# A change to a kernel

A Trainium2 kernel in raw Bass. Each change is traced through the code before it is run; then its result is given, and at the end why.

## The inputs

From the reference program:

~~~python
D_MODEL = 1024
BATCH = 1
SEQ = 512
DEPTH = 1
DEC_BATCH = 8
DEC_SEQ = 16
PAST_LEN = 512
CHUNK = 64
N_MEM = 256
EPS = 1e-6
GDN_HEADS = 4
GDN_DK = 128
GDN_DV = 128
GDN_CONV = 4
GDN_QK = GDN_HEADS * GDN_DK
GDN_V = GDN_HEADS * GDN_DV
GDN_CONV_DIM = 2 * GDN_QK + GDN_V
SC_DIM = 256
SC_GROUPS = 4
SC_CONV = 3
SB_HEADS = 4
SB_DH = 64
SB_W = SB_HEADS * SB_DH
SB_BLOCK = 128
D_MIX = GDN_V + SC_DIM + SB_W
IN_SIZES = (GDN_QK, GDN_QK, GDN_V, GDN_V, GDN_HEADS, GDN_HEADS,
            SC_DIM, SC_DIM, SC_DIM, SB_W, SB_W, SB_W)
D_IN = 2 * GDN_QK + 2 * GDN_V + 2 * GDN_HEADS + 3 * SC_DIM + 3 * SB_W
MEM_HEADS = 4
MEM_DH = 128
MEM_W = MEM_HEADS * MEM_DH
D_FF = 2816
FFN_CONV = 3
kernel_name = "hybrid_streaming_encoder_step"
F32 = jnp.float32
~~~

The reference program's inputs, by name, type and shape:

~~~text
x_prompt: float32 [1, 512, 1024]
x_sample: float32 [8, 16, 1024]
mem_prompt: float32 [1, 256, 1024]
state_gdn: float32 [1, 8, 4, 128, 128]
cache_gdn_conv: float32 [1, 8, 3, 1536]
cache_sc_conv: float32 [1, 8, 2, 256]
cache_sb_k: float32 [1, 8, 512, 4, 64]
cache_sb_v: float32 [1, 8, 512, 4, 64]
cache_mem_k: float32 [1, 8, 256, 4, 128]
cache_mem_v: float32 [1, 8, 256, 4, 128]
cache_ffn_conv: float32 [1, 8, 2, 2816]
norm_mix_g: float32 [1, 1024]
w_in: float32 [1, 1024, 3592]
gdn_conv_w: float32 [1, 4, 1536]
gdn_A_log: float32 [1, 4]
gdn_dt_bias: float32 [1, 4]
gdn_norm_g: float32 [1, 128]
sc_conv_w: float32 [1, 3, 256]
sc_norm_g: float32 [1, 256]
sb_norm_g: float32 [1, 256]
w_mix_out: float32 [1, 1024, 1024]
norm_mem_g: float32 [1, 1024]
mem_in_norm_g: float32 [1, 1024]
w_mq: float32 [1, 1024, 512]
w_mk: float32 [1, 1024, 512]
w_mv: float32 [1, 1024, 512]
mq_norm_g: float32 [1, 128]
mk_norm_g: float32 [1, 128]
w_mo: float32 [1, 512, 1024]
norm_ffn_g: float32 [1, 1024]
w_gate: float32 [1, 1024, 2816]
w_up: float32 [1, 1024, 2816]
ffn_conv_w: float32 [1, 3, 2816]
w_down: float32 [1, 2816, 1024]
~~~

## The kernel

This version passes the check below. Parts that the changes do not touch are left out, as marked.

~~~python
import concourse.bass as bass
from concourse import mybir
from contextlib import ExitStack
import math
F32 = mybir.dt.float32
F32R = mybir.dt.float32r
ALU = mybir.AluOpType
ACT = mybir.ActivationFunctionType
AX = mybir.AxisListType
P = 128
D_MODEL, SEQ, DEC_BATCH, DEC_SEQ, PAST_LEN = 1024, 512, 8, 16, 512
KD = D_MODEL // P
TOK = SEQ + DEC_BATCH * DEC_SEQ
PT = SEQ // P
# ... lines 15 to 17 left out
HEADS, DK = 4, 128
GDN_DIM = 3 * HEADS * DK
SC_DIM, SB_W, SB_DH = 256, 256, 64
# ... lines 21 to 29 left out
BLK = 2048
LEVELS = 7
# ... lines 32 to 34 left out
SAMPLE_LEVELS = 4
# ... lines 36 to 43 left out
EARLY = 1152
ARENA = 16512
R0 = ARENA
R1 = R0 + NT * D_MODEL * 4
R2 = R1 + 2 * KD * TOK * 4
RF = R2 + 5 * BLK * 4
# ... lines 50 to 53 left out
TILE = 2048
# ... lines 55 to 61 left out
def hybrid_step(nc, A, O):
    ctx = ExitStack()
    with ctx:
        at_r5 = [R5]
        def at(name, shape, offset, dt=F32):
            return nc.alloc_sbuf_tensor_at(name, shape, dt, offset=offset)
# ... lines 68 to 76 left out
        def spread(ap, axis, shape):
            return ap.unsqueeze(axis).to_broadcast(shape)
        xres = at("xres", [P, NT, D_MODEL], R0)
        mhi = at("mhi", [P, KD, N_MEM], EARLY, F32R)
        memT = at("memT", [P, KD, N_MEM], RF)
        mlo = at("mlo", [P, KD, N_MEM], RF, F32R)
        scr = [at(f"scr{n}", [P, HEADS, P], R0 + 2048 * n) for n in range(10)]
# ... lines 84 to 86 left out
        hhi = at("hhi", [P, KD, TOK], R1, F32R)
        hlo = at("hlo", [P, KD, TOK], R1 + KD * TOK * 4, F32R)
        junk_mk = at("junk_mk", [P, HEADS, P], R3)
        SLOT = (EARLY, EARLY + 4096, EARLY + 8192, MEMV - 4096, RF, RF + 4096,
# ... lines 91 to 95 left out
        XT = [at(f"XT{n}", [P, HEADS, P], EARLY + TILE * n) for n in range(NT)]
        qkD = [at(f"qkD{n}", [P, HEADS, P], EARLY + TILE * (NT + n) if n < 2 else RF + TILE * (n - 2)) for n in range(NT)]
        LT = [at(f"LT{n}", [P, HEADS, P], R5 + TILE * n) for n in range(NT)]
        BT = TILE // 2
        XTb = [at(f"XTb{n}", [P, HEADS, BLOCK], R0 + TILE * (1, 1, 3, 3, 5)[n] + BT * (n % 2)) for n in range(NT)]
        Xb = [at(f"Xb{n}", [P, HEADS, BLOCK], MEMV - 4096 + BT * n if n < PT else R0 + TILE * 5 + BT) for n in range(NT)]
        lmb = [at(f"lmb{n}", [P, HEADS, BLOCK], MEMV + BT * n if n < PT else CQ + BT * (n - PT)) for n in range(LM_RING)]
        stS = at("stS", [P, DEC_BATCH, HEADS, P], R1 + 20480)
        stP = [at(f"stP{n}", [P, HEADS, P], R1 + 20480 + 16384 + 2048 * n) for n in range(2)]
        mkraw = [at(f"mkraw{n}", [P, 2, 512], R1 + 12288 + 4096 * n if n < 7 else EARLY) for n in range(DEC_BATCH)]
# ... lines 106 to 112 stand in the diff
        rG = [at(f"rG{n}", [P, TOK], KT + TOK * 4 * n) for n in range(2)]
        mxhi = at("mxhi", [P, KD, TOK], R3 + 4 * TOK * 4, F32R)
        mxlo = at("mxlo", [P, KD, TOK], R1, F32R)
        sqA = [at(f"sqA{n}", [P, TOK], EARLY + 2560 * n if n < 4 else RF + 2560 * (n - 4) if n < 7 else SLOT[3]) for n in range(8)]
        sumrow = at("sumrow", [P, TOK], EARLY + 4 * 2560)
        qdiag = [at(f"qdiag{n}", [P, HEADS, P], EARLY + TILE * n) for n in range(2)]
# ... lines 119 to 125 left out
        qkvz = at("qkvz", [P, 16, TOK], R3)
        cq = at("cq", [P, 2, TOK], CQ)
        cq_odd = [at(f"cq_odd{n}", [P, SEQ], o) for n, o in enumerate((R0 + 18016, R3 + 38912))]
# ... lines 129 to 150 left out
        pz = [at(f"pz{n}", [P, HEADS, 2, P], RF + 2 * TILE * n) for n in range(2)]
# ... lines 152 to 157 left out
        v1, v2, v3 = [at(f"v{n + 1}", [P, HALF], (RF + 3 * TILE, R0 + 12288, R0 + 13568)[n]) for n in range(3)]
# ... lines 159 to 163 left out
        w8pad = at("w8pad", [P, KD, 32], MEMV)
        memkT = keep("memkT", [P, HEADS, N_MEM])
        assert at_r5[0] == MEMV
        memv = keep("memv", [P, 2, 512])
# ... lines 168 to 175 stand in the diff
        ones = keep("ones", [P, P])
        uptri = keep("uptri", [P, P])
        up16 = keep("up16", [P, P])
        same16 = keep("same16", [P, P])
        same64 = keep("same64", [P, P])
        lmask = keep("lmask", [P, LEVELS, P])
        at_ones = at_r5[0] - (5 + LEVELS) * P * 4
        T_AT = {"gate": (R0, R0 + 6144), "up": (RF, at_ones)}
# ... lines 184 to 189 left out
        xq = {(0, 0): at("xq11", [P, half_block, HALF], RF), (0, 1): at("xq12", [P, half_block, HALF], at_ones),
# ... lines 191 to 211 left out
        beta = keep("beta", [P, NT, HEADS])
# ... lines 213 to 219 left out
        kdec = keep("kdec", [P, NT, HEADS])
        bege = keep("bege", [P, NT, HEADS])
# ... lines 222 to 230 left out
        bank = [ctx.enter_context(nc.psum_tensor(f"bank{b}", [P, 512], F32)) for b in range(8)]
        bank_full = [sem(f"bank_full{b}") for b in range(8)]
        bank_free = [sem(f"bank_free{b}") for b in range(8)]
        w_loaded = [sem(f"w_loaded{n}") for n in range(3)]
        s = {n: sem(n) for n in (
            "eps_ready", "ident_ready", "consts", "small_loaded", "gains_loaded", "w_first", "w_first_lo", *[f"x_loaded{n}" for n in range(X_PARTS)], "ones_ready", "xhi_ready", "xlo_ready", "sqx_ready", "sqs_ready", "rx_ready",
# ... lines 237 to 243 stand in the diff
            "alo_ready", "out_sb", "out_mk", "out_mv", "out_rows", "out_frows", "out_pstate", "out_sstate",
            "quarters", "s_raw", "s_hi", "s_lo", *[f"t{n}_{k}" for n in ("raw", "hi", "lo") for k in ("gate", "up")],
            "rows_kept", "rows_back", "tap_ready", "out_y", "dve_chain", "act_chain", "pool_chain")}
        def flat(t):
            return t[:, :, :].rearrange("p a b -> p (a b)")
        def quad(b):
            return bank[b][:, :].rearrange("p (a b) -> p a b", a=4)
        def eighths(b):
            return bank[b][:, :].rearrange("p (a b) -> p a b", a=8)
        def conv_s(t):
            return t[:, PAD + SEQ:PAD + SEQ + DEC_BATCH * (PAD + DEC_SEQ)].rearrange("p (b t) -> p b t", b=DEC_BATCH)
        def apart(t, n):
            return t.rearrange("p a (b c t) -> p a b c t", b=DEC_BATCH // 2, c=2)[:, :, :, n, :]
# ... lines 257 to 261 left out
        def last_level(i):
            return LEVELS - 2 if i < PT else SAMPLE_LEVELS - 1
        def half64(g):
            return slice(BLOCK * g, BLOCK * g + BLOCK)
# ... lines 266 to 269 left out
        def mixed(f):
            return qkvz[:, f, :] if f < 4 else yb[:, f - 4, :] if f < 6 else yc[:, f - 6, :]
# ... lines 272 to 274 left out
        use = {}
        rings = {"all": tuple(range(8)), "main": (0, 1, 2, 3, 4, 5), "long": (6, 7), "bulk": (0, 1, 2), "woven": (3, 4, 5), "few": (0, 1), "cq": (5, 7, 0, 1), "out": (0, 1, 2, 3, 4), "sums": (5, 6, 7), "tail": (5, 6, 7, 0, 1, 2, 3, 4), "gdn": (2, 3, 4, 5, 6, 7)}
        ring_at = {name: 0 for name in rings}
        ring = ["main"]
        ksteps = [0]
        ends = {}
        def filled(eng, key):
            b, n = use[key]
            eng.wait_ge(bank_full[b], n)
            return b
        def evacuated(eng, key):
            b, n = use[key]
            eng.wait_ge(bank_free[b], n)
# ... lines 288 to 342 left out
        GN = (4, 5, 6, 7, 0, 1, 2, 3)
# ... lines 344 to 359 left out
        def _(pe):
            T = nc.tensor
            def take(key, long=False, at=None):
                at = "long" if long else at or ring[0]
                b = rings[at][ring_at[at] % len(rings[at])]
                ring_at[at] += 1
                turns[b] += 1
                use[key] = (b, turns[b])
                if turns[b] > 1:
                    pe.wait_ge(bank_free[b], turns[b] - 1)
                return b
            def done(ins, key):
                ins.then_inc(bank_full[use[key][0]], 1)
# ... lines 373 to 460 left out
            def rows_tiles(name, half, blks, left, ts):
# ... lines 462 to 464 left out
                for i in blks:
# ... lines 466 to 468 left out
                    for b, t in zip(bs, ts):
                        tt = slice(t * P, (t + 1) * P)
# ... lines 471 to 550 left out
            def values(n):
# ... lines 552 to 560 left out
                for b2 in range(2):
                    pe.wait_ge(s[f"v_cache_loaded{2 * x + b2}"], 16)
                for j in range(5):
                    for g in range(4):
                        b2, hp = divmod(g, 2)
# ... lines 566 to 691 left out
            def key_products(i):
                tt = slice(i * P, (i + 1) * P)
                for name, f0 in (("kk", 4), ("qk", 0)):
                    b = take((name, i))
                    for h in range(HEADS):
                        ins = T.matmul(bank[b][:, h * P:(h + 1) * P], qkvz[:, 4 + h, tt], qkvz[:, f0 + h, tt],
# ... lines 698 to 718 left out
            def level_products(n):
                y = dx = None
                if n < len(LM_ORDER):
                    l, i = LM_ORDER[n]
                    pe.wait_ge(s["lm_ready"], n + 1)
                    pe.wait_ge(s["xb_ready"], n + 1)
                    y = packed(take(("Y", l, i)))
                if n >= LAG:
                    l2, i2 = LM_ORDER[n - LAG]
                    evacuated(pe, ("Y", l2, i2))
                    dx = packed(take(("dX", l2, i2)))
                for h in range(HEADS):
# ... lines 731 to 736 left out
                    if dx is not None:
# ... lines 738 to 740 left out
                        if h == HEADS - 1:
                            done(last_dx, ("dX", l2, i2))
            def turn_vk(i):
                tt = slice(i * P, (i + 1) * P)
                for name, f0 in (("Vt", 8), ("Kt", 4)):
                    b = take((name, i))
                    for h in range(HEADS):
                        ins = T.transpose(bank[b][:, h * P:(h + 1) * P], qkvz[:, f0 + h, tt], ident[:, :])
                    done(ins, (name, i))
# ... lines 750 to 753 left out
            turn_vk(PT)
            fill()
            upper, lower = half64(0), half64(1)
            for i in range(PT):
                evacuated(pe, ("dX", LEVELS - 2, i))
                b = take(("X", LEVELS - 2, i))
                for h in range(HEADS):
                    ins = T.transpose(packed(b)[upper, h, :], XT[i][upper, h, upper], ident[upper, upper])
                done(ins, ("X", LEVELS - 2, i))
            turn_vk(0)
            for i in range(PT):
                evacuated(pe, ("X", LEVELS - 2, i))
                b = take(("Y", LEVELS - 1, i))
                for h in range(HEADS):
                    ins = T.matmul(packed(b)[lower, h, :], LT[i][upper, h, lower], Xb[i][upper, h, :], start=True, stop=True)
                done(ins, ("Y", LEVELS - 1, i))
            for i in range(PT):
                evacuated(pe, ("Y", LEVELS - 1, i))
                b = take(("dX", LEVELS - 1, i))
# ... lines 773 to 786 stand in the diff
                    b = take(("gn", n, h), at="main" if n < 4 else "sums")
                    done(T.matmul(bank[b][:, 0:HALF], (ones if GN[n] < 4 else same64)[:, :],
                                  sqG[n % 2][:, h * HALF:(h + 1) * HALF], start=True, stop=True), ("gn", n, h))
            def by_sample(b, h, left):
                for b2 in range(2):
# ... lines 792 to 819 stand in the diff
                b = take(("oT", 0))
                for h in range(HEADS):
                    ins = T.transpose(bank[b][:, h * P:(h + 1) * P], smp_o[:, h, :], ident[:, :])
                done(ins, ("oT", 0))
            def sample_states(h):
# ... lines 825 to 884 stand in the diff
            ring[0] = "out"
            left_y = lambda h, k: (mxhi[:, GN[k], :], mxlo[:, GN[k], :])
            down("out", 0, B_OUT[0], left_y, NT, ready_y)
            ring[0] = "tail"
# ... lines 889 to 894 left out
            def memory_rows(name, blks, part, bs, behind=lambda kk: None):
                lo_cut(pe, blks[part])
                wh, wl = wv(whi, blks[part]), wv(wlo, blks[part])
                for kk in range(4):
                    k = 4 * part + kk
                    for t in range(2):
                        o, tt = bank[bs[t]][:, :], slice(t * P, (t + 1) * P)
                        T.matmul(o, mhi[:, k, tt], wh[:, kk, :], start=(k == 0), stop=False)
                        T.matmul(o, mhi[:, k, tt], wl[:, kk, :], start=False, stop=False)
                        ins = T.matmul(o, mlo[:, k, tt], wh[:, kk, :], start=False, stop=(k == KD - 1))
# ... lines 905 to 1002 left out
            def sample_values():
# ... lines 1004 to 1006 left out
                for h in range(HEADS):
                    for nb in range(2):
                        for b2 in range(2):
                            for p in range(DEC_BATCH // 2):
                                bt, r = 2 * p + b2, slice(32 * p, 32 * p + 32)
                                if h == 0 and nb == 0:
                                    pe.wait_ge(s[f"v_cache_loaded{bt}"], 32)
# ... lines 1014 to 1063 left out
            def seven(kind, j):
# ... lines 1065 to 1074 left out
                def w_part(k, c):
                    return corner(wh, k, c), corner(wl, k, c)
# ... lines 1077 to 1106 left out
        def _(sp):
# ... lines 1108 to 1127 left out
            def load_v(bt):
                D(vraw[bt][:, :, :], A["cache_sb_v"][bt].rearrange("(j p) c -> p j c", p=P)).then_inc(s[f"v_cache_loaded{bt}"], 16)
# ... lines 1130 to 1164 left out
            for bt in range(DEC_BATCH):
                D(stS[:, bt, :, :], A["state_gdn"][bt].rearrange("h k v -> k h v")).then_inc(s["st_loaded"], 16)
# ... lines 1167 to 1171 left out
            D(O["p_gdn_state"].rearrange("h k v -> k h v"), stP[(PT - 1) % 2][:, :, :]).then_inc(s["out_pstate"], 16)
# ... lines 1173 to 1195 left out
            def load_mem_v(bt):
                D(mkraw[bt][:, :, :], A["cache_mem_v"][bt].rearrange("(j p) c -> p j c", p=P))\
                    .then_inc(s[f"v_cache_loaded{bt}"], 16)
# ... lines 1199 to 1237 left out
        def _(pool):
# ... lines 1239 to 1259 left out
            G.tensor_tensor(add4[:, :], add4[:, :], ident[:, 96:104], ALU.add).then_inc(s["add4_ready"], 1)
# ... lines 1261 to 1294 left out
            for l in range(1, LEVELS):
# ... lines 1296 to 1302 left out
            for l in range(LEVELS):
                up = lmask[:, l + 1, :] if l < LEVELS - 1 else uptri[:, :]
                link(G.tensor_tensor(lmask[:, l, :], up, lmask[:, l, :], ALU.subtract))
            link(G.tensor_copy(lmask[lower, 0:LEVELS - 1, upper], lmask[lower, 0:LEVELS - 1, lower]))
# ... lines 1307 to 1309 left out
            for q in range(1, 8):
                link(G.tensor_tensor(newi[:, 0:16], newi[:, 0:16], newi[:, 16 * q:16 * q + 16], ALU.add))
            link(G.tensor_copy(newm[0:64, 96:112], newi[0:64, 0:16]))
            link(G.tensor_copy(newm[64:P, 112:128], newi[64:P, 0:16]))
            G.tensor_scalar(newi[:, :], newm[:, :], -1.0, 1.0, ALU.mult, ALU.add).then_inc(s["consts"], 1)
# ... lines 1315 to 1321 left out
            def decays(i):
                pool.wait_ge(s["dt_ready"], i + 1)
                if i >= 2:
                    pool.wait_ge(s["lt_ready"], i - 1)
                G.tensor_tensor(scr[8 + i % 2][:, :, :], scr[4 + i % 2][:, :, :],
                                spread(tri(i)[:, :], 1, [P, HEADS, P]), ALU.mult).then_inc(s["dtu_ready"], 1)
            def level_mask(n):
# ... lines 1329 to 1331 left out
                G.tensor_tensor(lmb[n % LM_RING][:, :, :], LTb[i][:, :, :], spread(lmask[:, l, upper], 1, [P, HEADS, BLOCK]),
                                ALU.mult).then_inc(s["lm_ready"], 1)
            def beta_source(i):
                if i >= 2:
                    filled(pool, ("brow", i - 2))
                G.tensor_tensor(rsrc[i % 2][1][:, :, :], spread(ident[:, :], 1, [P, HEADS, P]),
                                spread(ratio[:, i, :], 2, [P, HEADS, P]), ALU.mult).then_inc(s["beta_src"], 1)
# ... lines 1339 to 1343 left out
            for i in range(NT):
# ... lines 1345 to 1350 left out
                pool.wait_ge(s["lb_ready"], i + 1)
                link(G.tensor_tensor(XTb[i][:, :, :], LTb[i][:, :, :], spread(lmask[:, 0, upper], 1, [P, HEADS, BLOCK]), ALU.mult))
                G.tensor_tensor(XTb[i][:, :, :], spread(bident[:, :], 1, [P, HEADS, BLOCK]), XTb[i][:, :, :], ALU.subtract)\
                    .then_inc(s["xt0_ready"], 1)
# ... lines 1355 to 1358 left out
            for n in range(PT + 2, len(LM_ORDER)):
                level_mask(n)
                if n == 15:
                    for j in range(NT):
# ... lines 1363 to 1369 stand in the diff
            evacuated(pool, ("vn", PT))
            for h in range(HEADS):
                if h >= 2:
                    filled(pool, ("dSs", h - 2, 1))
                G.tensor_tensor(vmask[h % 2][:, :, :], spread(smp_vn[:, h, :], 1, [P, DEC_BATCH, P]),
                                spread(own8[:, :], 2, [P, DEC_BATCH, P]), ALU.mult).then_inc(s["vm_ready"], 1)
# ... lines 1376 to 1388 left out
            for k in range(2):
                G.tensor_tensor(xq[0, k][:, :, :], quarter(hhi, 0, k).bitcast(F32), quarter(hlo, 0, k).bitcast(F32), ALU.add)\
# ... lines 1391 to 1406 left out
        def _(act_e):
# ... lines 1408 to 1414 left out
            def cut_hi(i):
# ... lines 1416 to 1418 left out
                elif i >= 2:
# ... lines 1420 to 1427 left out
            def rstd(col, n=1, width=D_MODEL, sem="rstd_ready"):
                link(V(stat[:, 1, col:col + n], stat[:, 0, col:col + n], ACT.Ln, bias=epsc[:, :], scale=1.0 / width))
                V(stat[:, 2, col:col + n], stat[:, 1, col:col + n], ACT.Exp, scale=-0.5).then_inc(s[sem], 1)
# ... lines 1431 to 1438 left out
            def token_hi(p):
                e.wait_ge(s[f"x_loaded{p}"], 16)
                for k in (2 * p, 2 * p + 1):
                    V(xhi[:, k, :], xT[:, k, :], ACT.Copy, scale=gains[:, 0, k:k + 1]).then_inc(s["xhi_ready"], 1)
# ... lines 1443 to 1458 left out
            for h in range(2):
                b = filled(e, ("rx", h))
                ins = V(rx[:, h * HALF:(h + 1) * HALF], bank[b][:, 0:HALF], ACT.Ln, bias=epsc[:, :], scale=1.0 / D_MODEL)
                ins.then_inc(bank_free[b], 1)
            evacuated(e, ("rx", 1))
            V(rx[:, :], rx[:, :], ACT.Exp, scale=-0.5).then_inc(s["rx_ready"], 1)
# ... lines 1465 to 1470 left out
            for t in range(NT):
                b = filled(e, ("ck", 0, t))
                V(ckv[:, t, :], bank[b][:, :], ACT.Copy, scale=rcol[:, t:t + 1]).then_inc(bank_free[b], 1)
# ... lines 1474 to 1479 left out
            def gate(ct):
                e.wait_ge(s["conv_done"], ct + 3)
                V(cb[ct % 2][:, PAD:PAD + TOK], qkvz[:, ct, :], ACT.Sigmoid).then_inc(s["sig_ready"], 1)
# ... lines 1483 to 1494 left out
            def square(c):
# ... lines 1496 to 1498 left out
                V(sqA[c][:, :], qkvz[:, c, :], ACT.Square).then_inc(s["sq_ready"], 1)
            scale = SB_DH ** -0.5
            def sb_in(n):
# ... lines 1502 to 1509 left out
                for g, (c0, c1) in enumerate(((640 - w, 640),) if kind == "p" else ((0, 512), (512, 640))):
# ... lines 1511 to 1513 left out
                    V(att_m[n % DEEP][:, c0:c1], z, ACT.Sigmoid, scale=-scale).then_inc(bank_free[b], 1)
# ... lines 1515 to 1545 left out
            def to_yc(hp):
                b = filled(e, ("oc", hp))
                V(yc[:, hp, 0:SEQ], bank[b][:, :], ACT.Copy).then_inc(bank_free[b], 1)
# ... lines 1549 to 1562 left out
            for u, (name, i, c, h) in enumerate(UNITS):
# ... lines 1564 to 1573 left out
                elif name != "sx":
                    if h == 0 and ct < 2:
                        e.wait_ge(s["conv_done"], ct + 1)
                    elif h == 0:
# ... lines 1578 to 1599 left out
            def decay_source(i):
                if i >= 2:
                    filled(e, ("grow", i - 2))
                for h in range(HEADS):
                    V(rsrc[i % 2][0][:, h, :], tri(i)[:, :], ACT.Copy, scale=gdec[:, i, h:h + 1])
                for h in range(HEADS):
                    ins = V(qdiag[i % 2][:, h, :], ident[:, :], ACT.Copy, scale=lnr[:, i, h, 0:1])
# ... lines 1607 to 1609 left out
            V(gtmp[:, 0], gba[:, :, 0:4], ACT.Exp, scale=-1.0)
            link(V(gtmp[:, 1], gtmp[:, 3], ACT.Abs))
            link(V(gtmp[:, 1], gtmp[:, 1], ACT.Exp, scale=-1.0))
# ... lines 1613 to 1621 left out
            V(ratio[:, :, :], ratio[:, :, :], ACT.Exp, scale=-0.5).then_inc(s["ratio_act"], 1)
            decay_source(1)
            z_out(2)
            def blocks_out(i):
                e.wait_ge(s["lt_ready"], i + 1)
                for g in range(2):
                    ins = V(LTb[i][half64(g), :, :], LT[i][half64(g), :, half64(g)], ACT.Copy)
                ins.then_inc(s["lb_ready"], 1)
            for i in range(NT):
                evacuated(e, ("gcol", i))
                V(kdec[:, i, :], gcs[:, i, 2, :], ACT.Exp)
                V(bege[:, i, :], gcs[:, i, 3, :], ACT.Exp)
# ... lines 1634 to 1639 left out
                V(scr[4 + i % 2][:, :, :], scr[4 + i % 2][:, :, :], ACT.Exp).then_inc(s["dt_ready"], 1)
                if i >= 2:
                    e.wait_ge(s["lt_ready"], i - 1)
                b = filled(e, ("grow", i))
                V(scr[6 + i % 2][:, :, :], quad(b), ACT.Exp).then_inc(bank_free[b], 1)
# ... lines 1645 to 1660 left out
            for j in range(4):
                V(qkvz[:, 12 + j, :], qkvz[:, 12 + j, :], ACT.Silu)
            e.preload_act_table_set(LN_EXP)
            upper, lower = half64(0), half64(1)
            for i in range(PT):
                b = filled(e, ("X", LEVELS - 2, i))
                V(Xb[i][upper, :, :], packed(b)[upper, :, :], ACT.Copy).then_inc(bank_free[b], 1)
            for i in range(PT):
                b = filled(e, ("Y", LEVELS - 1, i))
# ... lines 1670 to 1685 stand in the diff
            def o_part(i):
                b = filled(e, ("o", i) if i < PT else ("oT", 0))
                V(qkvz[:, 0:HEADS, i * P:(i + 1) * P], quad(b), ACT.Copy).then_inc(bank_free[b], 1)
            def group_rms(n):
                if n >= 2:
                    e.wait_ge(s["y_ready"], n - 1)
                for h in range(2):
                    b = filled(e, ("gn", n, h))
                    V(rG[n % 2][:, h * HALF:(h + 1) * HALF], bank[b][:, 0:HALF], ACT.Ln, bias=epsc[:, :],
                      scale=1.0 / (DK if GN[n] < 4 else SB_DH)).then_inc(bank_free[b], 1)
                evacuated(e, ("gn", n, 1))
                V(rG[n % 2][:, :], rG[n % 2][:, :], ACT.Exp, scale=-0.5).then_inc(s["rf_ready"], 1)
# ... lines 1698 to 1710 stand in the diff
                    vn_part(PT)
                elif i == 1:
                    b = filled(e, ("o", PT))
                    V(smp_o[:, :, :], quad(b), ACT.Copy).then_inc(bank_free[b], 1)
                elif i == 2:
                    o_part(PT)
                    filled(e, ("Kt", PT - 1))
# ... lines 1718 to 1734 left out
            for k in range(KD):
                ins = V(mhi[:, k, :], memT[:, k, :], ACT.Copy, scale=gains[:, 1, k:k + 1])
# ... lines 1737 to 1747 left out
            for t in range(2):
                b = filled(e, ("mk", 0, t))
                for h in range(HEADS):
                    ins = V(junk_mk[:, h, :], bank[b][:, h * P:(h + 1) * P], ACT.Square, scale=stat[:, 2, t:t + 1],
# ... lines 1752 to 1754 left out
            def query_out(c):
                for h in range(2):
                    b = filled(e, (("mq", c // 2), c % 2, h))
                    V(qm[:, c, h * HALF:(h + 1) * HALF], bank[b][:, 0:HALF], ACT.Copy, scale=gmq[:, :])
# ... lines 1759 to 1763 left out
            for t in range(2):
                b = filled(e, ("memkT", t))
                V(memkT[:, :, t * P:(t + 1) * P], quad(b), ACT.Copy).then_inc(bank_free[b], 1)
# ... lines 1767 to 1770 left out
            V(qscale[:, 0].rearrange("p t h -> p (t h)"), bank[b][:, 0:HEADS * NT], ACT.Ln, bias=epsc[:, :], scale=1.0 / DK)\
                .then_inc(bank_free[b], 1)
            evacuated(e, ("mqc", 0))
            V(qscale[:, 1], qscale[:, 0], ACT.Exp, scale=-0.5).then_inc(s["qroot_ready"], 1)
            cut_hi(B_MO[0][0])
            def soft(i):
# ... lines 1777 to 1779 left out
                for h in range(HEADS):
                    b = filled(e, ("ms", i, h // 2)) if h % 2 == 0 else b
                    ins = V(probs[i % 2][:, h, :], bank[b][:, (h % 2) * N_MEM:(h % 2 + 1) * N_MEM], ACT.Exp,
                            bias=mstat[:, 1, i, h:h + 1], scale=qscale[:, 0, i, h:h + 1], accum_out=mstat[:, 2, i, h:h + 1])
# ... lines 1784 to 1792 left out
            def om_part(i):
                b = filled(e, ("om", i))
                V(omhi[:, :, i * P:(i + 1) * P], quad(b), ACT.Copy).then_inc(s["om_hi"], 1)
            def sample_probs_turned():
                e.wait_ge(s["pz_ready"], 1)
                for g in range(2):
                    b = filled(e, ("pT", PT, g))
                    for n in range(2):
                        ins = V(apart(pz[n][:, 2 * g:2 * g + 2, :, :].rearrange("p h n t -> p (h n) t"), n), apart(quad(b), n), ACT.Copy)
# ... lines 1802 to 1821 left out
            V(oms[:, :, :], quad(b), ACT.Copy).then_inc(bank_free[b], 1)
# ... lines 1823 to 1841 left out
            def first_tap(ct):
# ... lines 1843 to 1849 left out
                V(out[:, SEQ:TOK].rearrange("p (b t) -> p b t", b=DEC_BATCH), conv_s(t)[:, :, first:first + DEC_SEQ],
                  ACT.Copy, scale=w).then_inc(s["tap_ready"], 1)
# ... lines 1852 to 1905 left out
        def _(dve):
# ... lines 1907 to 2017 left out
            def gdn_conv(ct):
# ... lines 2019 to 2024 left out
                conv(t, qkvz[:, ct, :], gcw[:, ct, :], 4, cst[:, ct, :], 3).then_inc(s["conv_done"], 1)
# ... lines 2026 to 2046 left out
            def gate_yb(c, h):
                b = filled(dve, ("sB", c, h))
                hs = slice(h * HALF, (h + 1) * HALF)
# ... lines 2050 to 2069 left out
            def beta_decay():
                dve.wait_ge(s["gates_act"], 2)
                link(V.tensor_scalar(gtmp[:, 0], gtmp[:, 0], 1.0, None, ALU.add))
                V.reciprocal(beta[:, :, :], gtmp[:, 0])
                link(V.tensor_scalar(gtmp[:, 2], gtmp[:, 3], 0.0, None, ALU.max))
                link(V.tensor_tensor(gtmp[:, 2], gtmp[:, 2], gtmp[:, 1], ALU.add))
                link(V.scalar_tensor_tensor(out=gdec[:, :, :], in0=gtmp[:, 2], scalar=-1.0,
                                            in1=spread(nA[:, :], 1, [P, NT, HEADS]), op0=ALU.mult, op1=ALU.mult))
                V.tensor_tensor(gown[:, :, :], spread(gdec[:, PT, :], 2, [P, HEADS, DEC_BATCH]),
                                spread(own8[:, :], 1, [P, HEADS, DEC_BATCH]), ALU.mult).then_inc(s["gates"], 1)
            def log_norms():
                evacuated(dve, ("norms", 0))
                link(V.tensor_tensor(ratio[:, :, :], lnr[:, :, :, 1], lnr[:, :, :, 0], ALU.subtract))
                V.tensor_scalar(lnr[:, :, :, 0], lnr[:, :, :, 0], -0.5, -0.5 * math.log(DK), ALU.mult, ALU.add)
                V.tensor_scalar(lnr[:, :, :, 1], lnr[:, :, :, 1], -0.5, None, ALU.mult).then_inc(s["l2_ready"], 1)
            def query_norm(i):
                dve.wait_ge(s["decay_row"], i + 1)
                V.tensor_tensor(rsrc[i % 2][0][:, :, :], rsrc[i % 2][0][:, :, :], qdiag[i % 2][:, :, :], ALU.add)                    .then_inc(s["decay_src"], 1)
            for u, (name, i, c, h) in enumerate(UNITS):
# ... lines 2089 to 2091 left out
                if u == 1:
# ... lines 2093 to 2095 left out
                    V.tensor_tensor(gtmp[:, 3], gba[:, :, 4:8], spread(dtb[:, :], 1, [P, NT, HEADS]), ALU.add)\
# ... lines 2097 to 2099 left out
                elif h == 1 and ct >= 0:
# ... lines 2101 to 2111 left out
            V.scalar_tensor_tensor(out=ratio[:, :, :], in0=ratio[:, :, :], scalar=DK ** 0.5, in1=beta[:, :, :],
# ... lines 2113 to 2116 left out
            def decay_part(i):
                b = filled(dve, ("gcol", i))
                link(V.tensor_tensor(gcs[:, i, 0, :], bank[b][:, 0:4], lnr[:, i, :, 1], ALU.subtract))
                V.tensor_tensor(gcs[:, i, 3, :], bank[b][:, 0:4], lnr[:, i, :, 1], ALU.add)
# ... lines 2121 to 2129 left out
                for h in range(HEADS):
                    ins = V.tensor_scalar(scr[4 + i % 2][:, h, :], bank[b][:, h * P:(h + 1) * P], gcs[:, i, 0, h:h + 1], RMAX,
                                          ALU.subtract, ALU.min)
                ins.then_inc(s["dif_ready"], 1)
            def turn_blocks(i, first=True):
                if first:
                    dve.wait_ge(s["xt0_ready"], i + 1)
                V.transpose(flat(Xb[i]), flat(XTb[i])).then_inc(s["xb_ready"], 1)
            decay_part(0)
            for i in range(NT):
                tt = slice(i * P, (i + 1) * P)
# ... lines 2141 to 2147 stand in the diff
                V.tensor_tensor(qkD[i][:, :, :], quad(b), d, ALU.mult).then_inc(bank_free[b], 1)
                b = filled(dve, ("kk", i))
                V.tensor_tensor(LT[i][:, :, :], quad(b), d, ALU.mult).then_inc(bank_free[b], 1)
                if i + 2 < NT:
                    query_norm(i + 2)
                evacuated(dve, ("kk", i))
                b = filled(dve, ("brow", i))
                V.tensor_tensor(LT[i][:, :, :], LT[i][:, :, :], quad(b), ALU.mult).then_inc(bank_free[b], 1)
                evacuated(dve, ("grow", i))
                er = scr[6 + i % 2]
                V.tensor_tensor(qkvz[:, 0:HEADS, tt], qkvz[:, 0:HEADS, tt], er[:, :, :], ALU.mult).then_inc(s["lt_ready"], 1)
                if i == 3:
                    cut_lo(B_SB)
                if i >= 1:
# ... lines 2162 to 2177 stand in the diff
                if n == 8:
                    gate_yb(0, 0)
                if n == 16:
                    gate_yb(0, 1)
                b = filled(dve, ("dX", l, i))
                if l < last_level(i):
                    V.tensor_tensor(XTb[i][:, :, :], XTb[i][:, :, :], packed(b), ALU.subtract).then_inc(bank_free[b], 1)
                    evacuated(dve, ("dX", l, i))
                    turn_blocks(i, first=False)
                    continue
                dve.wait_ge(s["xt_zero"], 1)
                for g in range(2):
                    ins = V.tensor_tensor(XT[i][half64(g), :, half64(g)], XTb[i][half64(g), :, :], packed(b)[half64(g), :, :],
# ... lines 2191 to 2196 left out
            for i in range(PT):
                b = filled(dve, ("dX", LEVELS - 1, i))
                V.tensor_copy(XT[i][half64(0), :, half64(1)], packed(b)[half64(0), :, :]).then_inc(bank_free[b], 1)
            def group_square(n):
                if n >= 2:
                    filled(dve, ("gn", n - 2, 1))
                V.tensor_tensor(sqG[n % 2][:, :], mixed(GN[n]), mixed(GN[n]), ALU.mult).then_inc(s["sqf_ready"], 1)
            def y_part(n):
# ... lines 2205 to 2208 left out
                if f < 4:
                    link(ins)
                    ins = V.tensor_tensor(mixed(f), mixed(f), qkvz[:, 12 + f, :], ALU.mult)
                ins.then_inc(s["y_ready"], 1)
            def sample_state(h):
                for g in range(2):
                    b = filled(dve, ("dSs", h, g))
                    for j in range(4):
                        bt = 4 * g + j
                        ins = V.scalar_tensor_tensor(out=stS[:, bt, h, :], in0=stS[:, bt, h, :], scalar=etotS[:, h, bt:bt + 1],
                                                     in1=bank[b][:, j * P:(j + 1) * P], op0=ALU.mult, op1=ALU.add)
                    ins.then_inc(bank_free[b], 1)
            for g in range(3):
                evacuated(dve, ("oc", g))
            evacuated(dve, ("sB", 1, 1))
            group_square(0)
# ... lines 2225 to 2230 stand in the diff
                else:
                    for h in range(HEADS):
                        ins = V.scalar_tensor_tensor(out=stP[i % 2][:, h, :], in0=stP[(i - 1) % 2][:, h, :], scalar=etot[:, i, h:h + 1],
# ... lines 2234 to 2258 stand in the diff
                b = filled(dve, (name, half, t))
                c = slice(512 * half, 512 * half + 512)
                V.tensor_tensor(xres[:, t, c], xres[:, t, c], bank[b][:, :], ALU.add).then_inc(bank_free[b], 1)
            def scaled_rows(kind, n, base, g, xn):
# ... lines 2263 to 2268 left out
            def norm_lo(kind, n):
                c = slice(n * P, (n + 1) * P)
# ... lines 2271 to 2297 left out
            for t in range(2):
                dve.wait_ge(s["mk_rstd"], 2 + t)
                c = slice(17 + 4 * t, 21 + 4 * t)
# ... lines 2301 to 2323 left out
            def om_part(i):
                dve.wait_ge(s["om_hi"], i + 1)
                b, _ = use[("om", i)]
                c = slice(i * P, (i + 1) * P)
                V.tensor_tensor(omlo[:, :, c], quad(b), omhi[:, :, c].bitcast(F32), ALU.subtract).then_inc(bank_free[b], 1)
# ... lines 2329 to 2331 left out
            for n in range(2):
                V.tensor_copy(apart(qz[n][:, :, :], n), apart(qm[:, :, SEQ:TOK], n)).then_inc(s["qz_ready"], 1)
# ... lines 2334 to 2586 left out
~~~

## The check

Each version is built for the chip and then run in the instruction-level simulator with its race detector on. The run must end, and the outputs must be finite and agree with the reference within bounds. A version can fail by a data race, a semaphore race, a deadlock, NaN or inf, wrong values, a read of memory that it has not written, or a refusal by the build. The simulator fills memory that was never written with NaN and refuses most reads of bytes that still belong to an earlier tile.

## Change 1, to the kernel above

~~~diff
--- before.py
+++ after.py
@@ -106,7 +106,7 @@
         kmT = [at(f"kmT{n}", [P, HEADS, N_MEM], EARLY + 4096 * n if n < 3 else R5 + 3328 + 4096 * (n - 3) if n < 5
                   else R1 + 4096 * (n - 5)) for n in range(DEC_BATCH)]
         vmask = [at(f"vmask{n}", [P, DEC_BATCH, P], R5 + 4096 * n) for n in range(2)]
-        apart_q, apart_w = [at("apart_q", [P, 2, HEADS, P], R1), at("apart_w", [P, 2, HEADS, P], R1 + 2 * TILE)]
+        apart_q, apart_k = [at("apart_q", [P, 2, HEADS, P], R1), at("apart_k", [P, 2, HEADS, P], R1 + 2 * TILE)]
         smp_vn, smp_o = [at(f"smp{n}", [P, HEADS, P], R1 + TILE * (4 + n)) for n in range(2)]
         rsrc = [[at(f"rsrc{n}{m}", [P, HEADS, P], CQ + TILE * (2 * n + m)) for m in range(2)] for n in range(2)]
         sqG = [at(f"sqG{n}", [P, TOK], CQ + TOK * 4 * n) for n in range(2)]
@@ -168,8 +168,8 @@
         at_cb = at_r5[0]
         cb = [keep(f"cb{n}", [P, 672]) for n in range(2)]
         LTb = [at(f"LTb{n}", [P, HEADS, BLOCK], at_cb + BT * n) for n in range(NT)]
-        smp_v, smp_kb, smp_kd = [at(f"smp_{n}", [P, HEADS, P], o) for n, o in
-                                 (("v", at_cb), ("kb", at_cb + 2688), ("kd", RF + 3 * TILE))]
+        smp_v, smp_u, smp_kd = [at(f"smp_{n}", [P, HEADS, P], o) for n, o in
+                                (("v", at_cb), ("u", at_cb + 2688), ("kd", RF + 3 * TILE))]
         xn3 = [at(f"xn3{n}", [P, D_MODEL], at_r5[0] - 2 * 2688 - 4096 * (2 - n)) for n in range(2)]
         junk3 = at("junk3", [P, D_MODEL], at_r5[0] - 2 * 2688)
         ident = keep("ident", [P, P])
@@ -237,7 +237,7 @@
             "hf_ready", "hhi_ready", "hlo_ready", "mrow_loaded", "memT_loaded", "mem_hi", "mem_lo", "mk_rstd", "pz_ready", "rstd_ready", "xn_ready", "h_hi_ready",
             "w_hi_ready", "w_lo_ready", "w_lo_dve", "w8_ready", "add4_ready", "kstep", "conv_done", "cq_zeros", "sig_ready", "silu_done", "sq_ready",
             "l2_ready", "ratio_act", "ratio_ready", "decay_row", "decay_src", "beta_src", "gates", "gates_act", "dif_ready", "dt_ready", "dtu_ready", "small_exp",
-            "lt_ready", "xt0_ready", "xb_ready", "xt_zero", "lb_ready", "lm_ready", "kd_ready", *[f"v_cache_loaded{n}" for n in range(DEC_BATCH)],
+            "lt_ready", "xt0_ready", "xb_ready", "xt_zero", "lb_ready", "lm_ready", "u_ready", *[f"v_cache_loaded{n}" for n in range(DEC_BATCH)],
             *[f"k_cache_loaded{n}" for n in range(DEC_BATCH)], "yb_ready", "apart_zero", "apart_ready", "A_ready", "q_blocks", "past_ready", "st_loaded", "vm_ready", "sqf_ready", "rf_ready", "y_ready",
             "yhi_ready", "ylo_ready", "xres_loaded", "gm_loaded", "f_loaded", "qroot_ready", "qscale_ready",
             "max_ready", "prob_ready", "om_hi", "qz_ready", "ffn_conv", "ffn_silu", "ahi_ready",
@@ -773,14 +773,41 @@
                 for h in range(HEADS):
                     ins = T.matmul(packed(b)[upper, h, :], Xb[i][lower, h, :], XT[i][lower, h, lower], start=True, stop=True)
                 done(ins, ("dX", LEVELS - 1, i))
-            def w_part(i):
-                evacuated(pe, ("dX", (LEVELS if i < PT else SAMPLE_LEVELS) - 1, i))
-                pe.wait_ge(s["kd_ready"], 1 if i == PT else i + 2)
-                b = take(("wT", i))
-                kb = smp_kb if i == PT else scr[2 + i % 2]
+            def state_keys(i):
                 for h in range(HEADS):
-                    ins = T.matmul(bank[b][:, h * P:(h + 1) * P], kb[:, h, :], XT[i][:, h, :], start=True, stop=True)
-                done(ins, ("wT", i))
+                    if h % 2 == 0:
+                        b = take(("kS", i, h // 2))
+                    ins = T.matmul(bank[b][:, h * P:(h + 1) * P], qkvz[:, 4 + h, i * P:(i + 1) * P], stP[(i - 1) % 2][:, h, :],
+                                   start=True, stop=True)
+                    if h % 2:
+                        done(ins, ("kS", i, h // 2))
+            def new_values(i):
+                b = take(("vn", i))
+                for h in range(HEADS):
+                    if i > 0 and h % 2 == 0:
+                        evacuated(pe, ("kS", i, h // 2))
+                    u = scr[i % 2] if i == 0 else scr[2 + i % 2]
+                    ins = T.matmul(bank[b][:, h * P:(h + 1) * P], XT[i][:, h, :], u[:, h, :], start=True, stop=True)
+                done(ins, ("vn", i))
+            def out_of_state(i):
+                b = take(("o", i))
+                for h in range(HEADS):
+                    T.matmul(bank[b][:, h * P:(h + 1) * P], stP[(i - 1) % 2][:, h, :], qkvz[:, h, i * P:(i + 1) * P],
+                             start=(h == 0), stop=False, skip_group_check=True)
+            def state_update(i):
+                evacuated(pe, ("vn", i))
+                evacuated(pe, ("Kt", i))
+                b = take(("dS", i))
+                for h in range(HEADS):
+                    ins = T.matmul(bank[b][:, h * P:(h + 1) * P], scr[4 + i % 2][:, h, :], scr[8 + i % 2][:, h, :],
+                                   start=True, stop=True)
+                done(ins, ("dS", i))
+            def out_of_values(i):
+                b = take(("o", i)) if i == 0 else use["o", i][0]
+                for h in range(HEADS):
+                    ins = T.matmul(bank[b][:, h * P:(h + 1) * P], scr[8 + i % 2][:, h, :], qkD[i][:, h, :],
+                                   start=(i == 0 and h == 0), stop=True, skip_group_check=True)
+                done(ins, ("o", i))
             def group_sum(n):
                 pe.wait_ge(s["sqf_ready"], n + 1)
                 for h in range(2):
@@ -792,28 +819,29 @@
                     for p in range(DEC_BATCH // 2):
                         r = slice(32 * p, 32 * p + 32)
                         ins = T.matmul(bank[b][r, h * P:(h + 1) * P], left[:, b2, h, r], stS[:, 2 * p + b2, h, :],
-                                       start=False, stop=(b2 == 1), skip_group_check=True)
+                                       start=(h == 0 and b2 == 0), stop=(b2 == 1), skip_group_check=True)
                 return ins
+            def sample_keys():
+                pe.wait_ge(s["st_loaded"], 16 * DEC_BATCH)
+                pe.wait_ge(s["apart_ready"], 1)
+                b = take(("kS", PT), long=True)
+                for h in range(HEADS):
+                    ins = by_sample(b, h, apart_k)
+                done(ins, ("kS", PT))
             def sample_new():
-                pe.wait_ge(s["st_loaded"], 16 * DEC_BATCH)
-                evacuated(pe, ("wT", PT))
-                evacuated(pe, ("Vt", PT))
+                evacuated(pe, ("kS", PT))
                 b = take(("vn", PT), long=True)
                 for h in range(HEADS):
-                    T.matmul(bank[b][:, h * P:(h + 1) * P], XT[PT][:, h, :], smp_v[:, h, :], start=(h == 0), stop=False,
-                             skip_group_check=True)
-                for h in range(HEADS):
-                    ins = by_sample(b, h, apart_w)
+                    ins = T.matmul(bank[b][:, h * P:(h + 1) * P], XT[PT][:, h, :], smp_u[:, h, :], start=True, stop=True)
                 done(ins, ("vn", PT))
             def sample_out():
-                evacuated(pe, ("vn", PT))
-                pe.wait_ge(s["apart_ready"], 1)
                 b = take(("o", PT), long=True)
                 for h in range(HEADS):
-                    T.matmul(bank[b][:, h * P:(h + 1) * P], qkD[PT][:, h, :], smp_vn[:, h, :], start=(h == 0), stop=False,
-                             skip_group_check=True)
+                    by_sample(b, h, apart_q)
+                evacuated(pe, ("vn", PT))
                 for h in range(HEADS):
-                    ins = by_sample(b, h, apart_q)
+                    ins = T.matmul(bank[b][:, h * P:(h + 1) * P], qkD[PT][:, h, :], smp_vn[:, h, :], start=False, stop=True,
+                                   skip_group_check=True)
                 done(ins, ("o", PT))
             def turn_sample_out():
                 evacuated(pe, ("o", PT))
@@ -825,60 +853,43 @@
                 evacuated(pe, ("Kt", PT))
                 pe.wait_ge(s["vm_ready"], h + 1)
                 for g in range(2):
-                    take(("dSs", h, g), at="main" if h < 2 else "sums")
+                    take(("dSs", h, g), at="long" if h < 2 else "sums")
                 for g in range(2):
                     done(T.matmul(bank[use["dSs", h, g][0]][:, :], smp_kd[half64(g), h, :],
                                   vmask[h % 2][half64(g), 4 * g:4 * g + 4, :], start=True, stop=True), ("dSs", h, g))
             ring[0] = "main"
-            w_part(PT)
-            w_part(0)
             turn_vk(1)
+            evacuated(pe, ("Vt", 0))
+            for j in range(PT):
+                evacuated(pe, ("dX", LEVELS - 1, j))
             for i in range(PT):
-                tt = slice(i * P, (i + 1) * P)
-                evacuated(pe, ("Vt", i))
-                evacuated(pe, ("wT", i))
                 if i > 0:
                     evacuated(pe, ("dS", i - 1))
-                b = take(("vn", i))
-                for h in range(HEADS):
-                    o = bank[b][:, h * P:(h + 1) * P]
-                    ins = T.matmul(o, XT[i][:, h, :], scr[i % 2][:, h, :], start=True, stop=(i == 0))
-                    if i > 0:
-                        ins = T.matmul(o, scr[6 + i % 2][:, h, :], stP[(i - 1) % 2][:, h, :], start=False, stop=True)
-                done(ins, ("vn", i))
-                if i + 1 < PT:
-                    w_part(i + 1)
-                evacuated(pe, ("vn", i))
-                evacuated(pe, ("Kt", i))
-                vn = scr[8 + i % 2]
-                b = take(("dS", i))
-                for h in range(HEADS):
-                    ins = T.matmul(bank[b][:, h * P:(h + 1) * P], scr[4 + i % 2][:, h, :], vn[:, h, :],
-                                   start=True, stop=True)
-                done(ins, ("dS", i))
-                b = take(("o", i))
-                for h in range(HEADS):
-                    o = bank[b][:, h * P:(h + 1) * P]
-                    ins = T.matmul(o, vn[:, h, :], qkD[i][:, h, :], start=True, stop=(i == 0))
-                    if i > 0:
-                        ins = T.matmul(o, stP[(i - 1) % 2][:, h, :], qkvz[:, h, tt], start=False, stop=True)
-                done(ins, ("o", i))
-                if i + 2 < PT:
-                    turn_vk(i + 2)
+                    state_keys(i)
+                    out_of_state(i)
+                new_values(i)
+                if i == 0:
+                    sample_keys()
+                elif i == 1:
+                    turn_vk(3)
+                elif i == 2:
+                    turn_sample_out()
+                else:
+                    sample_states(1)
+                state_update(i)
+                out_of_values(i)
+                if i == 0:
+                    turn_vk(2)
                 group_sum(i)
                 if i == 0:
                     sample_new()
                 elif i == 1:
                     sample_out()
+                elif i == 2:
                     sample_states(0)
-                elif i == 2:
-                    turn_sample_out()
-                    sample_states(1)
-                else:
-                    sample_states(2)
             def ready_y(h, k):
-                if h == 0 and k == 1:
-                    sample_states(3)
+                if h == 0 and k in (1, 2):
+                    sample_states(1 + k)
                 if h == 0 and 2 <= k <= 5:
                     group_sum(2 + k)
                 pe.wait_ge(s["ylo_ready"], k + 1)
@@ -1363,7 +1374,7 @@
                         ins = G.memset(XT[j][:, :, :], 0.0)
                     ins.then_inc(s["xt_zero"], 1)
             passed(pool, B_SB)
-            G.memset(apart_w[:, :, :, :], 0.0)
+            G.memset(apart_k[:, :, :, :], 0.0)
             G.memset(apart_q[:, :, :, :], 0.0).then_inc(s["apart_zero"], 1)
             for i in B_OUT[0]:
                 cut_lo(i)
@@ -1670,16 +1681,10 @@
                 V(Xb[i][lower, :, :], packed(b)[lower, :, :], ACT.Copy, scale=-1.0).then_inc(bank_free[b], 1)
             e.wait_ge(s["apart_zero"], 1)
             for n in range(2):
+                V(apart(apart_k[:, n, :, :], n), apart(qkvz[:, HEADS:2 * HEADS, SEQ:TOK], n), ACT.Copy)
+            for n in range(2):
                 ins = V(apart(apart_q[:, n, :, :], n), apart(qkvz[:, 0:HEADS, SEQ:TOK], n), ACT.Copy)
             ins.then_inc(s["apart_ready"], 1)
-            def w_part(i):
-                b = filled(e, ("wT", i))
-                if i < PT:
-                    ins = V(scr[6 + i % 2][:, :, :], quad(b), ACT.Copy, scale=-1.0)
-                else:
-                    for n in range(2):
-                        ins = V(apart(apart_w[:, n, :, :], n), apart(quad(b), n), ACT.Copy, scale=-1.0)
-                ins.then_inc(bank_free[b], 1)
             def vn_part(i):
                 b = filled(e, ("vn", i))
                 V((smp_vn if i == PT else scr[8 + i % 2])[:, :, :], quad(b), ACT.Copy).then_inc(bank_free[b], 1)
@@ -1698,13 +1703,9 @@
             def y_hi(n):
                 e.wait_ge(s["y_ready"], n + 1)
                 V(mxhi[:, GN[n], :], mixed(GN[n]), ACT.Copy).then_inc(s["yhi_ready"], 1)
-            w_part(PT)
-            w_part(0)
             cut_hi(B_OUT[0][1])
             for i in range(PT):
                 vn_part(i)
-                if i + 1 < PT:
-                    w_part(i + 1)
                 o_part(i)
                 group_rms(i)
                 if i == 0:
@@ -2141,7 +2142,8 @@
                 if i + 1 < NT:
                     decay_part(i + 1)
                 dve.wait_ge(s["small_exp"], i + 1)
-                V.tensor_tensor(bege[:, i, :], bege[:, i, :], beta[:, i, :], ALU.mult)
+                V.scalar_tensor_tensor(out=bege[:, i, :], in0=bege[:, i, :], scalar=-1.0, in1=beta[:, i, :],
+                                       op0=ALU.mult, op1=ALU.mult)
                 dve.wait_ge(s["dtu_ready"], i + 1)
                 d = scr[8 + i % 2][:, :, :]
                 b = filled(dve, ("qk", i))
@@ -2162,16 +2164,17 @@
                     turn_blocks(i - 1)
             def vk_part(i):
                 b = filled(dve, ("Vt", i))
-                slots = (smp_v, smp_kb, smp_kd) if i == PT else (scr[i % 2], scr[2 + i % 2], scr[4 + i % 2])
+                slots = (smp_v, smp_kd) if i == PT else (scr[i % 2], scr[4 + i % 2])
                 if 2 <= i < PT:
                     filled(dve, ("dS", i - 2))
                 V.tensor_tensor(slots[0][:, :, :], quad(b), spread(beta[:, i, :], 2, [P, HEADS, P]), ALU.mult)\
                     .then_inc(bank_free[b], 1)
                 b = filled(dve, ("Kt", i))
-                V.tensor_tensor(slots[1][:, :, :], quad(b), spread(bege[:, i, :], 2, [P, HEADS, P]), ALU.mult)\
-                    .then_inc(s["kd_ready"], 1)
-                V.tensor_tensor(slots[2][:, :, :], quad(b), spread(kdec[:, i, :], 2, [P, HEADS, P]), ALU.mult)\
+                V.tensor_tensor(slots[1][:, :, :], quad(b), spread(kdec[:, i, :], 2, [P, HEADS, P]), ALU.mult)\
                     .then_inc(bank_free[b], 1)
+            def left_values(i, h, b, v, u):
+                return V.scalar_tensor_tensor(out=u[:, h, :], in0=bank[b][:, h * P:(h + 1) * P], scalar=bege[:, i, h:h + 1],
+                                              in1=v[:, h, :], op0=ALU.mult, op1=ALU.add)
             for n, (l, i) in enumerate(LM_ORDER):
                 if n == PT:
                     turn_blocks(PT)
@@ -2225,6 +2228,13 @@
             group_square(1)
             vk_part(1)
             for i in range(PT):
+                if i > 0:
+                    for g in range(2):
+                        evacuated(dve, ("Vt", i))
+                        b = filled(dve, ("kS", i, g))
+                        for h in (2 * g, 2 * g + 1):
+                            ins = left_values(i, h, b, scr[i % 2], scr[2 + i % 2])
+                        ins.then_inc(bank_free[b], 1)
                 b = filled(dve, ("dS", i))
                 if i == 0:
                     V.tensor_copy(stP[0][:, :, :], quad(b)).then_inc(bank_free[b], 1)
@@ -2234,25 +2244,33 @@
                                                      in1=bank[b][:, h * P:(h + 1) * P], op0=ALU.mult, op1=ALU.add)
                     ins.then_inc(bank_free[b], 1)
                 evacuated(dve, ("dS", i))
+                if i == 0:
+                    b = filled(dve, ("kS", PT))
+                    for h in range(HEADS):
+                        ins = left_values(PT, h, b, smp_v, smp_u)
+                    ins.then_inc(bank_free[b], 1)
                 if i + 2 < PT:
                     vk_part(i + 2)
                 if i >= 1:
                     y_part(i - 1)
                     if i < 3:
                         group_square(i + 1)
-                        sample_state(i - 1)
+                    if i == 2:
+                        sample_state(0)
             y_part(3)
-            sample_state(2)
+            sample_state(1)
             for i in range(PT):
                 evacuated(dve, ("o", i))
             evacuated(dve, ("oT", 0))
             group_square(4)
-            sample_state(3)
+            sample_state(2)
             group_square(5)
             for h in range(HEADS):
                 y_part(4 + h)
                 if h < 2:
                     group_square(6 + h)
+                if h == 0:
+                    sample_state(3)
                 if h == 1:
                     cut_lo(B_OUT[1][0])
             def add_res(name, half, t):
~~~

### Trace

**Step 1. The hunks in order.**
- Buffers: `apart_w` becomes `apart_k` at the same R1+4096. `smp_kb` becomes `smp_u` at the same at_cb+2688. Semaphore `kd_ready` becomes `u_ready`.
- PE helpers: `w_part` goes. `state_keys`, `new_values`, `out_of_state`, `state_update` and `out_of_values` arrive, with PSUM keys `kS`, `vn`, `o`, `dS`.
- `by_sample` gets `start=(h == 0 and b2 == 0)`; `sample_keys` is new; `sample_new` and `sample_out` are reordered.
- `sample_states`: h<2 moves from ring "main" to "long" (6, 7); h≥2 stays in "sums" (5, 6, 7).
- PE loop: the order is rewritten. `sample_states(0)` is in trip 2, (1) in trip 3, (2) and (3) in `ready_y` at k=1 and k=2.
- Pool: the memset is renamed. ACT: `apart_k` is filled from the keys and `w_part` is removed.
- DVE: `bege` is negated; `vk_part` loses one product; `left_values` writes `scr[2 + i % 2]` and `smp_u`; `sample_state(h)` calls move later, and (3) now follows `y_part(4)`.

**Step 2. Algebra and sign.** The old form was XT·(beta v) plus (−XT·kb)·S. The new u is beta v + (−bege)(K S), then XT·u. `bege` is per token, which is the partition of the `kS` output, so `scalar=bege[:, i, h:h + 1]` fits. The values agree.

**Step 3. `start` in `by_sample`.** Could a start clear live partial sums? For h=0, b2=0 each of the four p writes its own 32-partition quadrant, and the Trainium skill's PSUM page says that `first_mm` clears the bank only in the quadrants written. Then h=0, b2=1 adds; h=1, b2=0 finds clear bits and overwrites. In `sample_out` the later `qkD` matmul with `start=False` finds every bit set and adds. `out_of_state` starts at h==0 only and `out_of_values` adds with start False for i>0. Both are sound.

**Step 4. Operand lifetimes.** Are the raw keys still there for `state_keys(3)`? `mxhi` starts at R3 + 4·TOK·4, so `mxhi[0..3]` lies on qkvz 4..7. With `GN = (4, 5, 6, 7, 0, 1, 2, 3)` these are written by `y_hi(4)` onward, after `y_ready` 5, and `y_part(4)` stands behind DVE's `evacuated(dve, ("o", i))` for every i. The keys are read by then. `mxhi[4..7]` lies on the values; `y_hi(0)` needs `y_part(0)` in DVE trip 1, which comes after `vk_part(3)` has consumed `Vt` 3. That is ordered too.

`smp_v` is read in `left_values(PT, ...)` with no explicit wait on `("Vt", PT)`. The preceding `evacuated(dve, ("dS", i))` waits on an increment by a later DVE instruction, so on the in-order engine that write is covered. `u` for i=3 reuses `scr[3]` after `kS` 3 is filled, and matmuls complete in program order, so `new_values(1)` has read it.

**Step 5. Main ring, six banks.** From trip 0, call the bank of `vn` 0 x: `dS` x+1, `o` x+2, `Vt2` x+3, `Kt2` x+4, gn x+5 and x. Trip 1: `kS` on x+1 and x+2, `o` on x+3 (needs `Vt2` freed by `vk_part(2)`, in DVE trip 0), `vn` on x+4, `turn_vk(3)` on x+5 and x (freed by `group_rms(0)`), `dS` on x+1, gn on x+2 and x+3. Trip 2: `kS` on x+4 and x+5 (`Vt3`, freed by `vk_part(3)` in DVE trip 1), `o` on x, `vn` on x+1, `oT` on x+2 (freed by `group_rms(1)`). Every wait meets a free that lies earlier in its engine's order.

**Step 6. Long ring, two banks.** Takes in order: `kS` PT, `vn` PT, `o` PT, dSs 0,0, dSs 0,1, dSs 1,0, dSs 1,1. The last two wait for `sample_state(0)`, which is in DVE trip 2, while the PE is in trip 3 after `new_values(3)`. DVE reaches it with `y_part(1)` and `group_square(3)` before it, both served. No cycle.

**Step 7. Sums ring, three banks: the tail.** Call the next ring position q.
- k=1: `sample_states(2)` takes q and q+1.
- k=2: `sample_states(3)` takes q+2 and q again. The second take waits for dSs 2,0 to be freed, and `sample_state(2)` sits after `group_square(4)` on DVE, so it comes.
- k=2, same call: `group_sum(4)` passes `sqf_ready` 5. For h=0 it takes q+1, freed by `sample_state(2)`. For h=1 it takes q+2, whose last user is dSs 3,0.

So `take(("gn", 4, 1), ...)` runs `pe.wait_ge(bank_free[b], turns[b] - 1)` and needs the free of dSs 3,0. Which instruction gives it? Only `sample_state(3)`, through `ins.then_inc(bank_free[b], 1)`. Where does DVE run that? Inside `for h in range(HEADS): y_part(4 + h)`, under `if h == 0: sample_state(3)`, hence after `y_part(4)`.

What does `y_part(4)` need? Its first lines are left out. It applies the group's root from `rG[n % 2]`, which ACT makes in `group_rms(4)` and signals by `rf_ready`. `group_rms(4)` runs `filled(e, ("gn", n, h))` for h=0 and h=1, so it needs `("gn", 4, 1)`, the very matmul the PE has not issued.

**Step 8. Can the cycle break?** PE waits on DVE's `sample_state(3)`; DVE waits in `y_part(4)` on ACT; ACT waits on gn 4,1 from the PE. All three queues are in order. Could the old order have had the same cycle? It made the same six takes (`sample_states(2)` in trip 3, (3) at k=1, then `group_sum(4)` at k=2), but DVE ran `sample_state(3)` between `group_square(4)` and `group_square(5)`, before any `y_part(4)`. The free of q+2 came without help from gn 4. Here the move behind `y_part(4)` closes the loop. The start q does not matter: the ring has three slots and five takes precede gn 4,1, so it always lands on the third one's bank. `down` runs in ring "out", which does not advance "sums".

**Step 9. Remaining places.** `smp_o` overlaps `mxlo[4]` at R1+10240, but its transpose precedes dSs 1,1 on the PE, and Pool's `vmask` 3 waits for that. The Pool lines after it are left out. `u_ready` has no printed user, which does no harm.

**Step 10. Weighing.** No data fault was found before the tail. The wait cycle in step 7 holds on every schedule, with the unseen head of `y_part` the only line not shown; without its wait it would read `rG` unordered. The forecast is that the run stops with PE, DVE and ACT waiting on each other in the output projection.

Verdict before the run: it deadlocks (chance of passing: 4 in 100).

### Result

The version deadlocked.

~~~text
DeadlockException: Deadlock detected!
simulate(): machine quiescent with 60 timeline(s) still parked — deadlock:
  core 0 I-10306: parked on SemWait { wait: SyncWait { sync_type: semaphore, id: 203, ant_name: Some("rf_ready"), wait_mode: sem_ge_imm, wait_value: Some(5), wait_reg: None }, receive_overhead_ns: 7 }
  core 0 I-3115: parked on SemWait { wait: SyncWait { sync_type: semaphore, id: 115, ant_name: Some("bank_free7"), wait_mode: sem_ge_imm, wait_value: Some(23), wait_reg: None }, receive_overhead_ns: 29 }
[cut]
~~~

## Trying a fix

Step 7 found it: `bank_free7` at 23 fits PE's `take(("gn", 4, 1), ...)`, `rf_ready` at 5 DVE's likely wait in `y_part(4)`; the list is cut. The repair must run `sample_state(3)` before `y_part(4)`; moving DVE's call keeps the new PE order.

~~~diff
--- before.py
+++ after.py
@@ -2266,10 +2266,9 @@
             sample_state(2)
             group_square(5)
+            sample_state(3)
             for h in range(HEADS):
                 y_part(4 + h)
                 if h < 2:
                     group_square(6 + h)
-                if h == 0:
-                    sample_state(3)
                 if h == 1:
                     cut_lo(B_OUT[1][0])
~~~

DVE now frees both banks of `sample_states(3)` before it needs root 4, so gn 4,1 can be taken. The stopped run shows that PE issues those products without `y_part(4)`, and `group_square(5)`, which needs only gn 3,1, stays ahead. No count or buffer changes. The remaining risk is a race or wrong value that the deadlock hid in left-out tail lines; the printed orderings make that unlikely. Chance of passing: 88 in 100.

The patched version passed the check.

The pass confirms the cycle is cured and its hidden tail runs; no chip ran the patched version. Only DVE's later place for `sample_state(3)`, behind `y_part(4)`, is given up. "must run" is too strong: on the printed waits, `group_sum(4)` before `sample_states(3)` at k=2 would also break the wait cycle, untested. "The stopped run shows" rests on matching a message to gn 4,1, which is likely, not shown.

## Why change 1 failed

A bank's next take may run only after the free of its last use, so that free must not wait, directly or through other engines, for anything that PE issues behind the take. The rule comes from the code's own waits and in-order queues. Before the change `sample_state(3)` stood between `group_square(4)` and `group_square(5)`, ahead of any need for the sums of group 4. The same waits would hang a chip (not run).

The trace in hindsight. Steps 7 and 8 decided it and hold. Recounted: five takes precede gn 4,1, and 5 mod 3 gives the third take's bank; the main-ring slots in step 5 and the seven long-ring takes in step 6 also hold.

The result bears on step 10's doubt: the unprinted head of `y_part` very likely waits on `rf_ready`. The trace missed that the cycle does not need that line: in the failing version `group_square(6)` also stands before `sample_state(3)`, and its printed `filled(dve, ("gn", n - 2, 1))` waits for gn 4,1 itself. Besides that head, at least three steps lean on left-out lines: step 4, that `vk_part(PT)` comes before the `dS` increment on DVE; step 8, that `down` does not take from "sums"; and step 9, for Pool's later lines. Since the cycle also rests on `down`, step 10 is wrong to call the head of `y_part` "the only line not shown". Step 5 stops in trip 2, so its claim that "Every wait" is met was shown only that far; the patched version's pass supports the rest.

To carry over. When a PSUM evacuation is moved later on its engine, or a take of its bank earlier on PE, list the next take of each bank it frees, and check that neither the evacuation nor anything now ahead of it on its engine waits, directly or through other engines, for anything that PE issues behind that take.
